# A change to a kernel

A Trainium2 kernel in Tile. Each change is traced through the code before it is run; then its result is given, and at the end why.

## The inputs

From the reference program:

~~~python
D_MODEL = 1024
BATCH = 1
SEQ = 1024
DEPTH = 1
GRID_W = 64
CTX_LEN = 256
RET_HEADS = 8
RET_QK_DIM = 64
RET_V_DIM = 128
RET_QK_WIDTH = RET_HEADS * RET_QK_DIM
RET_V_WIDTH = RET_HEADS * RET_V_DIM
CHUNK = 128
ROPE_BASE = 10000.0
FOURIER_GROUPS = 4
FOURIER_GROUP_DIM = 128
FOURIER_WIDTH = FOURIER_GROUPS * FOURIER_GROUP_DIM
Q_OFF = 0
K_OFF = Q_OFF + RET_QK_WIDTH
V_OFF = K_OFF + RET_QK_WIDTH
G_OFF = V_OFF + RET_V_WIDTH
F_OFF = G_OFF + RET_V_WIDTH
IN_COLS = F_OFF + FOURIER_WIDTH
N_BRANCHES = 2
FFN_DIM = 2816
CONV_W = 3
N_MOD = 6
EPS = 1e-6
kernel_name = "hybrid_retention_fourier_convffn_dit_block"
_drawn_inputs = setup_inputs
def setup_inputs(seed: int = 0) -> dict:
    key = jax.random.key(seed)
    ks = jax.random.split(key, 24)
    def nrm(k, shape, scale):
        return jax.random.normal(k, shape, jnp.float32) * scale
    d = D_MODEL
    base_decay = jnp.log(-jnp.log1p(-(2.0 ** (-5.0 - jnp.arange(RET_HEADS, dtype=jnp.float32)))))
    return {
        "x": nrm(ks[0], (BATCH, SEQ, d), 1.0),
        "c": nrm(ks[1], (BATCH, d), 1.0),
        "ctx": nrm(ks[2], (BATCH, CTX_LEN, d), 1.0),
        "c_ctx": nrm(ks[3], (d,), 1.0),
        "w_mod": nrm(ks[4], (DEPTH, d, N_MOD * d), 0.5 * d ** -0.5),
        "b_mod": nrm(ks[5], (DEPTH, N_MOD * d), 0.01),
        "norm1_w": 1.0 + nrm(ks[6], (DEPTH, d), 0.05),
        "w_in": nrm(ks[7], (DEPTH, d, IN_COLS), d ** -0.5),
        "ret_decay_f": base_decay[None] + nrm(ks[8], (DEPTH, RET_HEADS), 0.1),
        "ret_decay_b": base_decay[None] + nrm(ks[9], (DEPTH, RET_HEADS), 0.1),
        "w_ret_out": nrm(ks[10], (DEPTH, RET_V_WIDTH, d), RET_V_WIDTH ** -0.5),
        "w_four_out": nrm(ks[11], (DEPTH, FOURIER_WIDTH, d), FOURIER_WIDTH ** -0.5),
        "w_branch_gate": nrm(ks[12], (DEPTH, d, N_BRANCHES * d), d ** -0.5),
        "b_branch_gate": nrm(ks[13], (DEPTH, N_BRANCHES * d), 0.01),
        "w_out": nrm(ks[14], (DEPTH, d, d), d ** -0.5),
        "norm2_w": 1.0 + nrm(ks[15], (DEPTH, d), 0.05),
        "w_up": nrm(ks[16], (DEPTH, d, 2 * FFN_DIM), d ** -0.5),
        "conv_w": nrm(ks[17], (DEPTH, CONV_W, 2 * FFN_DIM), CONV_W ** -0.5),
        "conv_b": nrm(ks[18], (DEPTH, 2 * FFN_DIM), 0.01),
        "w_down": nrm(ks[19], (DEPTH, FFN_DIM, d), FFN_DIM ** -0.5),
        "final_norm_w": 1.0 + nrm(ks[20], (d,), 0.05),
    }
def setup_inputs(seed=0):
    import zlib
    import numpy as np
    out = dict(_drawn_inputs(seed))
    spreads = {}
    factors = {'b_mod': 4.894, 'norm1_w': 4.289, 'b_branch_gate': 33.104, 'norm2_w': 3.36, 'conv_b': 8.0}
    for name, (base, spread) in spreads.items():
        noise = np.random.default_rng([zlib.crc32(name.encode()), seed]).standard_normal(out[name].shape)
        drawn = base * np.exp(spread * noise) if base else spread * noise
        out[name] = __import__('jax').numpy.asarray(drawn.astype(out[name].dtype))
    for name, factor in factors.items():
        out[name] = (out[name] * factor).astype(out[name].dtype)
    return out
~~~

## The kernel

This version passes the check below.

~~~python
from contextlib import ExitStack
import concourse.bass as bass
import concourse.tile as tile
from concourse import mybir
from concourse.masks import make_identity
from concourse._compat import with_exitstack
F32 = mybir.dt.float32
F32R = mybir.dt.float32r
I32 = mybir.dt.int32
AF = mybir.ActivationFunctionType
ALU = mybir.AluOpType
PSUM = bass.MemoryType.PSUM
DRAM = bass.MemoryType.DRAM
P = 128
D = 1024
L = 1024
LC = 256
KD = D // P
NT = L // P
H = 8
QK = 64
FF = 2816
NF = FF // P
EPS = 1e-6
GRID_W = 64
T4 = 16
WPRI = 0
ONACT = (1, 1, 0)
MODS = (2, 2, 2, 2)
ONPOOL = (3,5)
SPLIT_U = ((1, 0),)
LOG2E = 1.4426950408889634
MAGIC = 12582912.0
LN2_HI = -0.693359375
LN2_LO = 2.12194440e-4
EXP_C = [1.0, 0.5, 1.0 / 6, 1.0 / 24, 1.0 / 120, 1.0 / 720, 1.0 / 5040]
@with_exitstack
def tile_block(ctx: ExitStack, tc: tile.TileContext, a: dict, out: bass.AP):
    nc = tc.nc
    V, S, T, G = nc.vector, nc.scalar, nc.tensor, nc.gpsimd
    dma = nc.sync.dma_start
    def tt(out, in0, in1, op):
        V.tensor_tensor(out=out, in0=in0, in1=in1, op=op)
    def tsc(out, in0, s1, op0, s2=None, op1=None):
        if op1 is None:
            V.tensor_scalar(out=out, in0=in0, scalar1=s1, scalar2=None, op0=op0)
        else:
            V.tensor_scalar(out=out, in0=in0, scalar1=s1, scalar2=s2, op0=op0, op1=op1)
    def stt(out, in0, s, in1, op0, op1):
        V.scalar_tensor_tensor(out=out, in0=in0, scalar=s, in1=in1, op0=op0, op1=op1)
    ADD, SUB, MUL = ALU.add, ALU.subtract, ALU.mult
    const = ctx.enter_context(tc.tile_pool(name="const", bufs=1))
    wp = ctx.enter_context(tc.tile_pool(name="wp", bufs=2))
    ap = ctx.enter_context(tc.tile_pool(name="ap", bufs=4))
    dr = ctx.enter_context(tc.tile_pool(name="dr", bufs=1, space=DRAM))
    ident = const.tile([P, P], F32, name="ident")
    make_identity(nc, ident)
    silrow = const.tile([P, D], F32, name="silrow")
    modc = const.tile([P, 4, KD], F32, name="modc")
    sel = const.tile([P, 2], F32, name="sel")
    bmodc = const.tile([P, 6, KD], F32, name="bmodc")
    norms = const.tile([P, 2, KD], F32, name="norms")
    a1 = const.tile([P, KD, 2], F32, name="a1")
    b1 = const.tile([P, KD, 2], F32, name="b1")
    a2 = const.tile([P, KD], F32, name="a2")
    b2 = modc[:, 2, :]
    bbg = const.tile([P, 16], F32, name="bbg")
    convw = const.tile([P, 2 * NF, 3], F32, name="convw")
    convb = const.tile([P, 2 * NF], F32, name="convb")
    mhalf = const.tile([P, 4], F32, name="mhalf")
    epsc = const.tile([P, 1], F32, name="epsc")
    ycx = silrow[:, :LC]
    ones = const.tile([P, 256], F32, name="ones")
    V.memset(mhalf, -0.5)
    V.memset(epsc, EPS)
    r_d = dr.tile([H, P, L], F32, name="r_d")
    sr_d = dr.tile([KD, P, L], F32, name="sr_d")
    t_d = dr.tile([KD, P, L], F32, name="t_d")
    g_d = [dr.tile([1, L], F32, name=f"g_d{i}") for i in range(2)]
    def split(hi, lo, src):
        S.copy(hi, src)
        tt(lo, src, hi.bitcast(F32), SUB)
    def wload(w, i, name, scale=None, pool=None):
        hi, lo = ((pool or wp).tile([P, 2048], F32R, tag=f"w{n}", name=f"{name}{i}{n}") for n in ("hi", "lo"))
        for s in range(2):
            raw = wp.tile([P, 1024], F32, tag="wraw", bufs=3, name=f"{name}{i}r{s}")
            dma(raw, w[i, s])
            if scale is not None:
                tt(raw, raw, scale, MUL)
            c = slice(s * 1024, s * 1024 + 1024)
            with tc.high_priority(offset=WPRI):
                split(hi[:, c], lo[:, c], raw)
        return hi, lo
    def wload_k(w, i, name, k=KD, scale=None, pool=None):
        return view(wload(w, i, name, scale, pool), "p (k n) -> p k n", k=k)
    def mm3(o, l, r, first, last):
        T.matmul(o, l[0], r[0], start=first, stop=False)
        T.matmul(o, l[0], r[1], start=False, stop=False)
        T.matmul(o, l[1], r[0], start=False, stop=last)
    def view(w, rest, **kw):
        return tuple(t.rearrange(rest, **kw) for t in w)
    def pick(w, *idx):
        return tuple(t[idx] for t in w)
    ALL = slice(None)
    def blk(i, n=P):
        return slice(i * n, i * n + n)
    pr = [ctx.enter_context(tc.tile_pool(name="pr0", bufs=2, space=PSUM))]
    kps = ctx.enter_context(ExitStack())
    kp = kps.enter_context(tc.tile_pool(name="kp", bufs=1, space=PSUM))
    rcount = [0]
    def mmt(name):
        return pm[0].tile([P, 1024], F32, tag="mm", name=name)
    pm = []
    def rt(name):
        rcount[0] += 1
        return pr[rcount[0] % len(pr)].tile([P, 512], F32, tag="r", name=name)
    def mod_cols(pool, sil, w, j):
        ps = rt(f"m1_{j}p")
        for s in range(2):
            raw = pool.tile([P, 1024], F32, tag="mraw", bufs=8, name=f"m1_{j}r{s}")
            dma(raw, w[j, s])
            for q in range(4):
                T.matmul(ps[32 * q:32 * q + 32, :256], sil[:, 4 * s + q, :], raw[:, blk(q, 256)],
                         start=(s == 0), stop=(s == 1), tile_position=(0, 32 * q))
        rows = pool.tile([P, 256], F32, tag="mrows", bufs=2, name=f"m1_{j}rows")
        S.copy(rows, ps[:, :256])
        pc = ps[:, 256:260]
        for b in range(2):
            T.matmul(pc[:, 2 * b:2 * b + 2], rows[:, blk(b)], sel, start=True, stop=True)
        tsc(a1[:, j, :], pc[:, 0:2], bmodc[:, 0, j:j + 1], ADD, 1.0, ADD)
        tsc(a1[:, j, :], a1[:, j, :], norms[:, 0, j:j + 1], MUL)
        tsc(b1[:, j, :], pc[:, 2:4], bmodc[:, 1, j:j + 1], ADD)
    def mod_dot(i):
        raw = wp.tile([P, 1024], F32, tag="wraw", bufs=3, name=f"mt{i}")
        dma(raw, a["wmT"][i])
        q, j = divmod(i, KD)
        acc = const.tile([P, 2], F32, tag="modh", bufs=2, name=f"mh{i}")
        for h in range(2):
            c = blk(h, 512)
            V.scalar_tensor_tensor(out=raw[:, c], in0=raw[:, c], scalar=1.0, in1=silrow[:, c], op0=MUL, op1=MUL,
                                   accum_out=acc[:, h:h + 1])
        stt(modc[:, q, j:j + 1], acc[:, 0:1], acc[:, 1:2], bmodc[:, 2 + q, j:j + 1], ADD, ADD)
        if j == KD - 1:
            if q == 1:
                stt(a2, modc[:, 1, :], 1.0, norms[:, 1, :], ADD, MUL)
            elif q != 2:
                ps = rt(f"gt{q}")
                T.transpose(out=ps[0:KD, 0:P], in_=modc[:, q, :], identity=ident)
                row = const.tile([KD, P], F32, tag="grow", name=f"gr{q}")
                S.copy(row, ps[0:KD, 0:P])
                dma(g_d[q // 3].rearrange("a (k p) -> (a k) p", p=P), row)
    def t2(pool, name, n=512, dt=F32, tag="t2"):
        return pool.tile([P, 512], dt, tag=tag, bufs=T2[tag], name=name)[:, :n]
    def expo(dst, x, pool, n, shift, lim):
        t1, tr, ti = (t2(pool, f"e{c}", n, dt, "t2b") for c, dt in (("k", F32), ("r", F32), ("i", I32)))
        tsc(x, x, -lim, ALU.max, 88.0, ALU.min)
        tsc(t1, x, LOG2E, MUL, MAGIC, ADD)
        tsc(t1, t1, -MAGIC, ADD)
        stt(tr, t1, LN2_HI, x, MUL, ADD)
        stt(tr, t1, LN2_LO, tr, MUL, ADD)
        tsc(ti, t1, 127.0 + shift, ADD)
        V.tensor_single_scalar(ti, ti, 23, op=ALU.logical_shift_left)
        tsc(t1, tr, EXP_C[6], MUL)
        for c in EXP_C[5::-1]:
            stt(t1, t1, c, tr, ADD, MUL)
        stt(dst, t1, 1.0, ti.bitcast(F32), ADD, MUL)
    def rstd_bc(pool, slices, n, name, y=None):
        ps = rt(f"ss{name}")
        for k in range(KD):
            sq = t2(pool, f"sq{name}{k}", n)
            q = 32 * (k % 4)
            S.activation(sq, slices[k], AF.Square)
            T.matmul(ps[q:q + 32, :n], ones[:, 0:32], sq, start=(k < 4), stop=(k >= 4), tile_position=(0, q))
        part = t2(pool, f"pt{name}", n)
        S.copy(part, ps[:, :n])
        T.matmul(ps[:, :n], ones[:, 128:256], part, start=True, stop=True)
        if y is None:
            y = pool.tile([P, 512], F32, tag="tab", bufs=3, name=f"y{name}")[:, :n]
        u, v = (t2(pool, f"{c}{name}", n) for c in "uv")
        S.activation(y, ps[:, :n], AF.Abs_reciprocal_sqrt, bias=epsc, scale=1.0 / D)
        tsc(v, ps[:, :n], 1.0 / D, MUL, EPS, ADD)
        tt(u, y, y, MUL)
        tt(u, u, v, MUL)
        tsc(u, u, -0.5, MUL, 1.5, ADD)
        tt(y, y, u, MUL)
        return y
    def h_slice(src, y, hi, lo, k, col, on_act):
        m, b = a1[:, k, col:col + 1], b1[:, k, col:col + 1]
        if on_act:
            tt(src, src, y, MUL)
            S.activation(src, src, AF.Identity, bias=b, scale=m)
            split(hi, lo, src)
        else:
            stt(src, src, m, y, MUL, MUL)
            S.activation(hi, src, AF.Identity, bias=b)
            stt(lo, src, b, hi.bitcast(F32), ADD, SUB)
    hT = [tuple(ap.tile([P, KD, 512], F32R, tag="A", name=f"h{t}{n}") for n in "hl") for t in range(2)]
    T2 = {"t2": 5}
    with tc.tile_pool(name="sp", bufs=1) as sp:
        xh = [sp.tile([P, KD, 512], F32, name=f"xh{t}") for t in range(2)]
        ccs = sp.tile([P, KD, 2], F32, name="ccs")
        sil = sp.tile([P, KD, 32], F32, name="sil")
        V.memset(sil, 0.0)
        dma(ccs, a["cc"])
        S.activation(sil[:, :, 0:2], ccs, AF.Silu)
        V.memset(ones[:, 0:128], 1.0)
        V.memset(ones[:, 128:256], 1.0 / 32)
        w0 = [None] * KD
        groups = [(0, slice(0, 256), (0, 1)), (0, slice(256, 512), (2, 3)), (1, slice(0, 512), (4, 5))]
        def load_x(g):
            t, c, _ = groups[g]
            for q in ((0, 1), (2, 3), (4, 5, 6, 7))[g]:
                nk = 4 if g < 2 else 2
                dma(xh[t][:, blk(q % (KD // nk), nk), c], a["xT"][q].rearrange("p (k n) -> p k n", k=nk))
        def x_slices(g):
            t, c, _ = groups[g]
            return [xh[t][:, k, c] for k in range(KD)]
        w0t = [tuple(wp.tile([P, 4, 512], F32R, tag=f"w{n}", name=f"w0{i}{n}") for n in ("hi", "lo")) for i in range(2)]
        def load_w0(q):
            raw = wp.tile([P, 1024], F32, tag="wraw", bufs=3, name=f"w0r{q}")
            dma(raw, a["w_qkv0"][q // 2, q % 2])
            raw = raw.rearrange("p (k n) -> p k n", k=2)
            for k in range(2):
                w0[2 * q + k] = pick(w0t[q // 2], ALL, 2 * (q % 2) + k)
            ks = slice(2 * (q % 2), 2 * (q % 2) + 2)
            split(w0t[q // 2][0][:, ks], w0t[q // 2][1][:, ks], raw)
        def k_step(k, n, ps):
            mm3(ps, pick(hT[n // 4], ALL, k, blk(n % 4)), w0[k], k == 0, k == KD - 1)
        def h_step(g, k):
            t, c, _ = groups[g]
            h_slice(xh[t][:, k, c], ys[g], hT[t][0][:, k, c], hT[t][1][:, k, c], k, 0, ONACT[g])
        def k_steps(g, k):
            for n in groups[g][2]:
                k_step(k, n, psk[n])
        def mod(k):
            if k < KD:
                mod_cols(sp, sil, a["wm1"], k)
                if k % 2 == 0:
                    load_w0(k // 2)
        def rms(g):
            c = groups[g][1]
            return rstd_bc(sp, x_slices(g), c.stop - c.start, f"x{g}")
        psk = [kp.tile([P, 512], F32, name=f"pk{n}") for n in range(6)]
        load_x(0)
        for t, n in ((bmodc, "bmodc"), (norms, "norms"), (sel, "sel")):
            dma(t, a[n])
        ys = [rms(0)]
        mod(0)
        h_step(0, 0)
        k_steps(0, 0)
        load_x(1)
        ys.append(rms(1))
        mod(1)
        h_step(1, 0)
        k_steps(1, 0)
        for g in range(2):
            h_step(g, 1)
            k_steps(g, 1)
        load_x(2)
        mod(2)
        ys.append(rms(2))
        h_step(2, 0)
        for g in range(2):
            h_step(g, 2)
            k_steps(g, 2)
        k_steps(2, 0)
        h_step(2, 1)
        mod(3)
        for k in range(1, KD):
            mod(k + 3)
            if k + 2 < KD:
                h_step(0, k + 2)
                h_step(1, k + 2)
            if k + 1 < KD:
                h_step(2, k + 1)
            if k == 4:
                cs = [sp.tile([P, 4, 256], F32, tag="mraw", bufs=8, name=f"cs{i}") for i in range(2)]
                for i in range(2):
                    dma(cs[i], a["ctxT"][:, 4 * i:4 * i + 4, :])
                rstd_bc(sp, [cs[k // 4][:, k % 4, :] for k in range(KD)], LC, "c", ycx)
            if k > 2:
                k_steps(0, k)
                k_steps(1, k)
            k_steps(2, k)
        psk += [rt(f"pk{n}") for n in (6, 7)]
        for k in range(KD):
            for n in (6, 7):
                k_step(k, n, psk[n])
        wg0 = wload_k(a["w_g"], 0, "wg")
    T2 = {"t2": 4, "t2b": 4}
    with tc.tile_pool(name="rp", bufs=1) as rp:
        def t4(name, shape=(4, 256), dt=F32):
            return rp.tile([P, *shape], dt, tag="t4", bufs=T4, name=name)
        ctt = [t4(f"ctt{i}") for i in range(2)]
        hc = [tuple(t4(f"hc{i}{n}", dt=F32R) for n in "hl") for i in range(2)]
        kcs = t4("kcs", (2, 512))
        s0_all = rp.tile([P, H, P], F32, name="s0_all")
        dec = rp.tile([P, 32], F32, name="dec")
        lg = rp.tile([P, 32], F32, name="lg")
        expc = rp.tile([P, 6], F32, name="expc")
        ropec = rp.tile([P, NT, 2, 32], F32, name="ropec")
        decm = rp.tile([P, 4, P], F32, name="decm")
        sm = rp.tile([P, 56], F32, name="sm")
        smx = rp.tile([P, 56], F32, name="smx")
        for t, n in ((ropec, "ropec"), (dec, "dec"), (expc, "expc"), (decm, "decm")):
            dma(t, a[n])
        for i in range(2):
            dma(ctt[i], a["ctxT"][:, 4 * i:4 * i + 4, :])
        def decay_tables(p):
            x = t2(rp, f"dx{p}", tag="t2b")
            tab = rp.tile([P, 4, P], F32, tag="tab", bufs=1, name=f"tab{p}")
            for i in range(2):
                h = 2 * p + i
                tsc(x[:, blk(i)], decm[:, 0, :], lg[:, h:h + 1], MUL)
                stt(x[:, blk(i)], decm[:, 1, :], lg[:, 8 + h:9 + h], x[:, blk(i)], MUL, ADD)
                tsc(x[:, blk(2 + i)], decm[:, 2 + i, :], lg[:, 24 + 2 * p + i:25 + 2 * p + i], MUL)
            expo(tab.rearrange("p a b -> p (a b)"), x, rp, 512, -3, 84.0)
            for i in range(2):
                stt(tab[:, i, :], ident, 0.125, tab[:, i, :], MUL, ADD)
            return tab
        def in_proj(wk, t, ps):
            for n in range(4):
                for k in range(KD):
                    mm3(ps[:, n, :], pick(hT[t], ALL, k, blk(n)), wk(k), k == 0, k == KD - 1)
        def rope(ps, dst, n0, nt, name):
            pv = ps.rearrange("p n (g two d) -> p n g two d", two=2, d=32)
            qv = dst.rearrange("p n (g two d) -> p n g two d", two=2, d=32)
            c = ropec[:, n0:n0 + nt, 0, :].unsqueeze(2).broadcast_to([P, nt, 4, 32])
            s = ropec[:, n0:n0 + nt, 1, :].unsqueeze(2).broadcast_to([P, nt, 4, 32])
            prod = []
            for i in range(2):
                u, w = [t2(rp, f"ro{name}{i}{j}", P * nt, tag="t2b").rearrange("p (n g d) -> p n g d", n=nt, g=4)
                        for j in range(2)]
                tt(u, pv[:, :, :, 0, :], s if i else c, MUL)
                tt(w, pv[:, :, :, 1, :], c if i else s, MUL)
                prod.append((u, w))
            for i in range(2):
                tt(qv[:, :, :, i, :], *prod[i], ADD if i else SUB)
        def ctx_proj(wk, name):
            ps = rt(name).rearrange("p (n c) -> p n c", n=2)
            for n in range(2):
                for k in range(KD):
                    mm3(ps[:, n, :], pick(hc[k // 4], ALL, k % 4, blk(n)), wk(k), k == 0, k == KD - 1)
            return ps
        def ctx_state(p, wk):
            vc = t2(rp, f"vc{p}").rearrange("p (n c) -> p n c", n=2)
            S.copy(vc, ctx_proj(wk, f"vc{p}"))
            kcfb = t2(rp, f"kcfb{p}").rearrange("p (j h f d) -> p j h f d", j=2, h=2, f=2)
            for j in range(2):
                for f in range(2):
                    c = 16 + 16 * j + 8 * f + 2 * p
                    tt(kcfb[:, j, :, f, :], kcs[:, j, blk(p)].rearrange("p (h d) -> p h d", h=2),
                       sm[:, c:c + 2].unsqueeze(2).broadcast_to([P, 2, QK]), MUL)
            ps = rt(f"s0{p}")
            for i in range(2):
                for j in range(2):
                    T.matmul(ps[:, blk(i)], kcfb[:, j, i].rearrange("p a b -> p (a b)"), vc[:, j, blk(i)],
                             start=(j == 0), stop=(j == 1))
            S.copy(s0_all[:, 2 * p:2 * p + 2, :], ps[:, :256].rearrange("p (h e) -> p h e", h=2))
        def retention(p, qkr, vt, tab, sg):
            kfb = [t4(f"kfb{p}{i}", (NT, P)) for i in range(2)]
            qT = t4(f"qT{p}", (L,))
            kT = t4(f"kT{p}", (L,))
            for i in range(2):
                for t in range(2):
                    for f in range(2):
                        S.mul(kfb[i][:, 4 * t:4 * t + 4, blk(f, QK)], qkr[t][:, :, P + QK * i:P + QK * i + QK],
                              sm[:, 8 * f + 2 * p + i:8 * f + 2 * p + i + 1])
            for i, dst in ((1, kT), (0, qT)):
                for t in range(2):
                    ps = rt(f"tr{p}{t}{i}")
                    for n in range(4):
                        T.transpose(out=ps[:, blk(n)], in_=qkr[t][:, n, blk(i)], identity=ident)
                    S.copy(dst[:, blk(t, 512)], ps)
            qfb, ss = [], []
            for i in range(2):
                h = 2 * p + i
                hp = blk(i, QK)
                qfb.append(t4(f"qfb{h}", (L,)))
                ss.append(t4(f"ss{h}", (NT, P)))
                s = ss[i]
                S.copy(s[0:64, 0, :], s0_all[0:64, h, :])
                S.copy(s[64:128, NT - 1, :], s0_all[64:128, h, :])
                kv = [rt(f"kv{h}{t}") for t in range(2)]
                for n in range(NT):
                    T.matmul(kv[n // 4][:, blk(n % 4)], kfb[i][:, n, :], vt[n // 4][:, n % 4, blk(i)],
                             start=True, stop=True)
                for n in range(NT - 1):
                    stt(s[0:64, n + 1, :], s[0:64, n, :], sm[0:64, 48 + h:49 + h],
                        kv[n // 4][0:64, blk(n % 4)], MUL, ADD)
                    m = NT - 1 - n
                    stt(s[64:128, m - 1, :], s[64:128, m, :], sm[64:128, 48 + h:49 + h],
                        kv[m // 4][64:128, blk(m % 4)], MUL, ADD)
                for f in range(2):
                    tt(qfb[i][blk(f, QK), :].rearrange("p (n c) -> p n c", n=NT),
                       qT[hp, :].rearrange("p (n c) -> p n c", n=NT),
                       tab[hp, 2 + f, :].unsqueeze(1).broadcast_to([QK, NT, P]), MUL)
            for i in range(2):
                for t in range(2):
                    h = 2 * p + i
                    hp = blk(i, QK)
                    sc = rt(f"sc{h}{t}")
                    for n in range(4):
                        c = blk(4 * t + n)
                        T.matmul(sc[:, blk(n)], kT[hp, c], qT[hp, c], start=True, stop=True)
                    pt = t2(rp, f"pt{h}{t}").rearrange("p (n c) -> p n c", n=4)
                    tt(pt, sc.rearrange("p (n c) -> p n c", n=4),
                       tab[:, i, :].unsqueeze(1).broadcast_to([P, 4, P]), MUL)
                    o = rt(f"o{h}{t}")
                    for n in range(4):
                        T.matmul(o[:, blk(n)], pt[:, n, :], vt[t][:, n, blk(i)], start=True, stop=False)
                        T.matmul(o[:, blk(n)], qfb[i][:, blk(4 * t + n)], ss[i][:, 4 * t + n, :],
                                 start=False, stop=True)
                    st = rp.tile([P, 4, 6], F32, tag="st", bufs=2, name=f"st{h}{t}")
                    mv = rp.tile([P, 4, 2], F32, tag="mv", bufs=2, name=f"mv{h}{t}")
                    rs = rp.tile([P, 4], F32, tag="rst", bufs=2, name=f"rst{h}{t}")
                    nm = rp.tile([P, 4], F32, tag="nm", bufs=2, name=f"nm{h}{t}")
                    for n in range(4):
                        V.bn_stats(st[:, n, :], o[:, blk(n)])
                        V.bn_aggr(mv[:, n, :], st[:, n, :])
                    tsc(rs, mv[:, :, 1], EPS, ADD)
                    G.tensor_tensor(out=rs, in0=rs, in1=mhalf, op=ALU.pow)
                    stt(nm, mv[:, :, 0], -1.0, rs, MUL, MUL)
                    on = t2(rp, f"on{h}{t}").rearrange("p (n c) -> p n c", n=4)
                    for n in range(4):
                        S.activation(on[:, n, :], o[:, blk(n)], AF.Identity, bias=nm[:, n:n + 1],
                                     scale=rs[:, n:n + 1])
                    ot = rt(f"ot{h}{t}")
                    for n in range(4):
                        T.transpose(out=ot[:, blk(n)], in_=on[:, n, :], identity=ident)
                    ro = t2(rp, f"rr{h}{t}")
                    tt(ro, ot, sg[i][:, blk(t, 512)], MUL)
                    dma(r_d[h][:, blk(t, 512)], ro)
        def gate_proj(p, w):
            sg = []
            for i in range(2):
                ps = mmt(f"g{p}{i}")
                for t in range(2):
                    for k in range(KD):
                        mm3(ps[:, blk(t, 512)], pick(w, ALL, k, blk(i)), pick(hT[t], ALL, k), k == 0, k == KD - 1)
                sg.append(t4(f"sg{p}{i}", (L,)))
                S.activation(sg[i], ps, AF.Silu)
            return sg
        def qkv_tiles(p):
            return [t4(f"qkr{p}{t}") for t in range(2)], [t4(f"v{p}{t}") for t in range(2)]
        qkr, vt = qkv_tiles(0)
        for n in range(NT):
            ps = psk[n].rearrange("p (n c) -> p n c", n=1)
            t, c = n // 4, slice(n % 4, n % 4 + 1)
            S.copy(qkr[t][:, c, :], ps[:, :, 0:256])
            S.copy(vt[t][:, c, :], ps[:, :, 256:512])
            if n % 4 == 3:
                rope(qkr[t], qkr[t], 4 * t, 4, f"0{t}")
        kps.close()
        pm.append(ctx.enter_context(tc.tile_pool(name="pm", bufs=2, space=PSUM)))
        pr.append(ctx.enter_context(tc.tile_pool(name="pr1", bufs=2, space=PSUM)))
        cs = [ctt[k // 4][:, k % 4, :] for k in range(KD)]
        for k in range(KD):
            h_slice(cs[k], ycx, hc[k // 4][0][:, k % 4, :], hc[k // 4][1][:, k % 4, :], k, 1, True)
        expo(lg, dec, rp, 32, 0, 87.0)
        tsc(lg, lg, -1.0, MUL)
        for f in range(2):
            tsc(smx[:, blk(f, 8)], lg[:, blk(f, 8)], expc[:, f:f + 1], MUL)
            for i in range(2):
                tsc(smx[:, 16 + 16 * i + 8 * f:24 + 16 * i + 8 * f], lg[:, blk(f, 8)],
                    expc[:, 2 + 2 * i + f:3 + 2 * i + f], MUL)
        tsc(smx[:, 48:56], lg[:, 16:24], float(P), MUL)
        expo(sm, smx, rp, 56, 0, 87.0)
        tab = decay_tables(0)
        sg = gate_proj(0, wg0)
        for i in range(2):
            w = wload_k(a["w_kc"], i, "wkc")
            S.copy(kcs[:, :, blk(i, 256)], ctx_proj(lambda k: pick(w, ALL, k), f"kc{i}"))
        for p in range(4):
            w = wload_k(a["w_v"], p, "wvc")
            ctx_state(p, lambda k: pick(w, ALL, k))
        dma(silrow, a["crow"].partition_broadcast(P))
        S.activation(silrow, silrow, AF.Silu)
        mods = list(range(4 * KD))
        def run_mods(n):
            for _ in range(min(n, len(mods))):
                mod_dot(mods.pop(0))
        retention(0, qkr, vt, tab, sg)
        for p in range(1, 4):
            qkr, vt = qkv_tiles(p)
            w = wload_k(a["w_qk"], p - 1, "wqk")
            for t in range(2):
                ps = mmt(f"qk{p}{t}").rearrange("p (n c) -> p n c", n=4)
                in_proj(lambda k: pick(w, ALL, k), t, ps)
                S.copy(qkr[t], ps)
                rope(qkr[t], qkr[t], 4 * t, 4, f"{p}{t}")
            w = wload_k(a["w_v"], p, "wv")
            for t in range(2):
                ps = mmt(f"v{p}{t}").rearrange("p (n c) -> p n c", n=4)
                in_proj(lambda k: pick(w, ALL, k), t, ps)
                S.copy(vt[t], ps)
            tab = decay_tables(p)
            run_mods(MODS[0])
            sg = gate_proj(p, wload_k(a["w_g"], p, "wg"))
            run_mods(MODS[1])
            retention(p, qkr, vt, tab, sg)
        for t, n in ((bbg, "bbg"), (convw, "convw"), (convb, "convb")):
            dma(t, a[n])
        def gate(w, js, cs, ss, name):
            pss = [mmt(f"{name}{c}") for c in cs]
            for t in range(2):
                for j, ps in zip(js, pss):
                    for k in range(KD):
                        mm3(ps[:, blk(t, 512)], pick(w, ALL, k, blk(j)), pick(hT[t], ALL, k), k == 0, k == KD - 1)
            for c, ps, s in zip(cs, pss, ss):
                S.activation(s, ps, AF.Sigmoid, bias=bbg[:, c:c + 1])
        for i in range(4):
            w = wload_k(a["w_bg"], i, "wbr")
            for j in range(2):
                s = t4(f"sr{2 * i + j}", (L,))
                gate(w, (j,), (2 * i + j,), (s,), "gr")
                dma(sr_d[2 * i + j], s)
                run_mods(MODS[2])
    with tc.tile_pool(name="zp", bufs=1) as zp, tc.tile_pool(name="fp", bufs=1) as fp:
        z = tuple(zp.tile([P, 4, L], F32R, name=f"z{n}") for n in "hl")
        fourc = zp.tile([P, 2304], F32, name="fourc")
        cdft = zp.tile([P, 256], F32, name="cdft")
        dma(fourc, a["fourc"])
        dma(cdft, a["cdft"])
        def fourier(g, ps):
            f = fp.tile([P, L], F32, tag="f", name=f"f{g}")
            S.copy(f, ps)
            eo = fp.tile([P, L], F32, tag="eo", name=f"eo{g}")
            e, o = eo[:, :512], eo[:, 512:]
            tt(e, f[:, :512], f[:, 512:], ADD)
            tt(o, f[:, :512], f[:, 512:], SUB)
            F = fp.tile([P, L], F32, tag="F", name=f"F{g}")
            for op, c in ((SUB, 1), (ADD, 256)):
                tt(F[:, c:c + 255], o[:, 1:256], o[:, 511:256:-1], op)
            S.copy(F[:, 0:1], o[:, 0:1])
            S.copy(F[:, 511:512], o[:, 256:257])
            tt(F[:, 768:1024], e[:, 0:256], e[:, 256:512], ADD)
            d = f[:, 0:256]
            tt(d, e[:, 0:256], e[:, 256:512], SUB)
            for op, c in ((SUB, 513), (ADD, 640)):
                tt(F[:, c:c + 127], d[:, 1:128], d[:, 255:128:-1], op)
            S.copy(F[:, 512:513], d[:, 0:1])
            S.copy(F[:, 767:768], d[:, 128:129])
            X = fp.tile([P, 10, P], F32, tag="X", name=f"X{g}")
            C, SN = cdft[:, 0:128], cdft[:, 128:256]
            for lo, blocks in ((0, [(0, C), (1, C), (2, SN), (3, SN)]), (4, [(4, C), (5, SN)]),
                               (6, [(6, cdft), (7, cdft)])):
                pc = rt(f"X{g}{lo}")
                c = 0
                for b, m in blocks:
                    n = m.shape[1]
                    T.matmul(pc[:, c:c + n], F[:, blk(b)], m, start=True, stop=True)
                    c += n
                V.tensor_copy(X[:, lo:lo + c // P, :], pc[:, :c].rearrange("p (b n) -> p b n", n=P))
            po, pe = rt(f"zo{g}"), rt(f"ze{g}")
            for i in range(2):
                T.matmul(po[:, 0:256], X[:, i, :], fourc[:, blk(i, 256)], start=(i == 0), stop=(i == 1))
            for i in range(2):
                T.matmul(po[:, 256:512], X[:, 2 + i, :], fourc[:, blk(2 + i, 256)], start=(i == 0), stop=(i == 1))
            T.matmul(pe[:, 0:128], X[:, 4, :], fourc[:, 1024:1152], start=True, stop=True)
            T.matmul(pe[:, 128:256], X[:, 5, :], fourc[:, 1152:1280], start=True, stop=True)
            for i in range(4):
                T.matmul(pe[:, 256:512], X[:, 6 + i, :], fourc[:, 1280 + 256 * i:1536 + 256 * i],
                         start=(i == 0), stop=(i == 3))
            q = fp.tile([P, 384], F32, tag="q", bufs=1, name=f"q{g}")
            S.copy(q[:, 0:256], po[:, 256:512])
            S.copy(q[:, 256:384], pe[:, 128:256])
            zf = fp.tile([P, L], F32, tag="zf", bufs=1, name=f"zf{g}")
            tt(zf[:, 1:512:2], po[:, 0:256], q[:, 0:256], SUB)
            tt(zf[:, 1023:512:-2], po[:, 0:256], q[:, 0:256], ADD)
            tt(zf[:, 2:511:4], pe[:, 0:128], q[:, 256:384], SUB)
            tt(zf[:, 1022:513:-4], pe[:, 0:128], q[:, 256:384], ADD)
            S.copy(zf[:, 0:1024:4], pe[:, 256:512])
            split(z[0][:, g, :], z[1][:, g, :], zf)
        for i in range(2):
            w = wload_k(a["w_f"], i, "wf")
            for j in range(2):
                ps = mmt(f"f{i}{j}")
                for t in range(2):
                    for k in range(KD):
                        mm3(ps[:, blk(t, 512)], pick(w, ALL, k, blk(j)), pick(hT[t], ALL, k), k == 0, k == KD - 1)
                fourier(2 * i + j, ps)
        wfo = None
        for i in range(4):
            w = wload_k(a["w_bg"], 4 + i, "wbf")
            if i % 2 == 0:
                wfo = wload_k(a["w_four"], i // 2, "wfo", 4, pool=zp)
            ss = [fp.tile([P, L], F32, tag="s", bufs=2, name=f"s{2 * i + j}") for j in range(2)]
            if i == 3:
                gate(w, (0, 1), (14, 15), ss, "gf")
            for j in range(2):
                m = 2 * i + j
                if i < 3:
                    gate(w, (j,), (8 + m,), (ss[j],), "gf")
                ps = mmt(f"fo{m}")
                for t in range(2):
                    for k in range(4):
                        mm3(ps[:, blk(t, 512)], pick(wfo, ALL, k, blk(m % 4)), pick(z, ALL, k, blk(t, 512)),
                            k == 0, k == 3)
                tt(ss[j], ss[j], ps, MUL)
                dma(t_d[m], ss[j])
                run_mods(MODS[3])
    def load_r(t):
        r = tuple(ap.tile([P, KD, 512], F32R, tag="A", name=f"r{t}{n}") for n in "hl")
        for q in range(4):
            raw = wp.tile([P, 1024], F32, tag="wraw", bufs=3, name=f"rraw{t}{q}")
            raw = raw.rearrange("p (h n) -> p h n", h=2)
            hs = slice(2 * q, 2 * q + 2)
            dma(raw, r_d[hs, :, blk(t, 512)].rearrange("h p n -> p h n"))
            split(r[0][:, hs, :], r[1][:, hs, :], raw)
        return r
    cp = ctx.enter_context(tc.tile_pool(name="cp", bufs=1))
    acc = [cp.tile([P, 4, L], F32, name=f"acc{t}") for t in range(2)]
    h2 = []
    def sum_sq(junk, src, ss, i):
        S.activation(junk, src, AF.Square, accum_out=ss[:, i:i + 1])
    def rms_rstd(ss):
        tt(ss[:, 0:1], ss[:, 0:1], ss[:, 1:2], ADD)
        tsc(ss[:, 0:1], ss[:, 0:1], 1.0 / D, MUL, EPS, ADD)
        G.tensor_tensor(out=ss[:, 0:1], in0=ss[:, 0:1], in1=mhalf[:, 0:1], op=ALU.pow)
        return ss[:, 0:1]
    def ssq(name):
        return const.tile([P, 2], F32, tag="ssq", bufs=8, name=f"ssq{name}")
    with tc.tile_pool(name="mp", bufs=2) as mp, tc.tile_pool(name="bp", bufs=2) as bp:
        g1 = mp.tile([P, L], F32, tag="g1", bufs=1, name="g1")
        dma(g1, g_d[0].partition_broadcast(P))
        r = load_r(0)
        for t in range(2):
            y = tuple((ap if t == 0 else bp).tile([P, KD, 512], F32R, tag="A" if t == 0 else "B", name=f"y{t}{n}")
                      for n in "hl")
            for i in range(4):
                w = wload_k(a["w_ret"], i, f"wr{t}")
                sr = mp.tile([P, 2, 512], F32, tag="xn", bufs=4, name=f"sr{t}{i}")
                tf = mp.tile([P, 2, 512], F32, tag="xn", bufs=4, name=f"tf{t}{i}")
                ms = slice(2 * i, 2 * i + 2)
                dma(sr, sr_d[ms, :, blk(t, 512)].rearrange("m p n -> p m n"))
                dma(tf, t_d[ms, :, blk(t, 512)].rearrange("m p n -> p m n"))
                ps = mmt(f"re{t}{i}").rearrange("p (m n) -> p m n", m=2)
                for j in range(2):
                    for k in range(KD):
                        mm3(ps[:, j, :], pick(w, ALL, k, blk(j)), pick(r, ALL, k), k == 0, k == KD - 1)
                for j in (slice(0, 2),) if i < 3 else (slice(0, 1), slice(1, 2)):
                    tt(sr[:, j], sr[:, j], ps[:, j], MUL)
                    tt(sr[:, j], sr[:, j], tf[:, j], ADD)
                    ys = slice(2 * i + j.start, 2 * i + j.stop)
                    split(y[0][:, ys, :], y[1][:, ys, :], sr[:, j])
            for n in range(4):
                dma(acc[t][:, n, :], a["xn"][4 * t + n])
            for i in range(4):
                w = wload_k(a["w_out"], i, f"wo{t}")
                if t == 0 and i == 2:
                    r = load_r(1)
                ps = mmt(f"wo{t}{i}").rearrange("p (n c) -> p n c", n=4) if i < 3 else None
                gb = g1[:, blk(i, 256)].unsqueeze(1)
                for n in range(4):
                    pn = ps[:, n, :] if i < 3 else rt(f"wo{t}{i}{n}")[:, :256]
                    for k in range(KD):
                        mm3(pn, pick(y, ALL, k, blk(n)), pick(w, ALL, k), k == 0, k == KD - 1)
                    if i == 3:
                        d = acc[t][:, n, blk(i, 256)]
                        tmp = mp.tile([P, L], F32, tag="xn", bufs=4, name=f"xt{t}{i}{n}")[:, :256]
                        tt(tmp, pn, g1[:, blk(i, 256)], MUL)
                        tt(d, d, tmp, ADD)
                        sum_sq(pn, d, sqs[n], 1)
                if i < 3:
                    tmp = mp.tile([P, 4, 256], F32, tag="xn", bufs=4, name=f"xt{t}{i}")
                    d = acc[t][:, :, blk(i, 256)]
                    tt(tmp, ps, gb.broadcast_to([P, 4, 256]), MUL)
                    tt(d, d, tmp, ADD)
                if i == 2:
                    sqs = [ssq(f"b{t}{n}") for n in range(4)]
                    junk = mp.tile([P, L], F32, tag="xn", bufs=4, name=f"junk{t}")
                    for n in range(4):
                        sum_sq(junk[:, 0:768], acc[t][:, n, 0:768], sqs[n], 0)
            h2.append(tuple(ap.tile([P, KD, 512], F32R, tag="A", name=f"h2{t}{n}") for n in "hl"))
            dg = mp.tile([P, 4, P], F32, tag="dg", bufs=1, name=f"dg{t}")
            for n in range(4):
                tsc(dg[:, n, :], ident, rms_rstd(sqs[n]), MUL)
            ps = rt(f"rb{t}")
            T.matmul(ps, ones[:, 0:128], dg.rearrange("p n c -> p (n c)"), start=True, stop=True)
            rb = mp.tile([P, 512], F32, tag="rb", bufs=1, name=f"rb{t}")
            S.copy(rb, ps)
            for k in range(KD):
                ps = rt(f"tr{t}{k}")
                for n in range(4):
                    T.transpose(out=ps[:, blk(n)], in_=acc[t][:, n, blk(k)], identity=ident)
                hf = mp.tile([P, 512], F32, tag="rraw", bufs=2, name=f"h2f{t}{k}")
                hi, lo = h2[t][0][:, k, :], h2[t][1][:, k, :]
                stt(hf, ps, a2[:, k:k + 1], rb, MUL, MUL)
                S.activation(hi, hf, AF.Identity, bias=b2[:, k:k + 1])
                stt(lo, hf, b2[:, k:k + 1], hi.bitcast(F32), ADD, SUB)
    with tc.tile_pool(name="ff", bufs=2) as ff:
        g2 = ff.tile([P, L], F32, tag="g2", bufs=1, name="g2")
        fnw = ff.tile([P, L], F32, tag="fnw", bufs=1, name="fnw")
        dma(g2, g_d[1].partition_broadcast(P))
        dma(fnw, a["fnw"].partition_broadcast(P))
        pts = []
        def down(q):
            last = q == NF // 2 - 1
            w = wload_k(a["w_down"], q, "wd", 2, scale=g2)
            for n in range(NT):
                src = acc[n // 4][:, n % 4, :]
                ss = ssq(f"f{n}") if last else None
                for c in range(2):
                    ps = rt(f"d{q}{n}{c}")
                    for k in range(2):
                        mm3(ps, pick(pts[q], ALL, k, blk(n)), pick(w, ALL, k, blk(c, 512)), k == 0, k == 1)
                    d = src[:, blk(c, 512)]
                    tt(d, d, ps, ADD)
                    if last:
                        sum_sq(ps, d, ss, c)
                if last:
                    rs = rms_rstd(ss)
                    ot = ff.tile([P, L], F32, tag="t", bufs=5, name=f"out{n}")
                    for c in ((0, 1024),) if n < NT - 2 else ((0, 512), (512, 1024)):
                        c = slice(*c)
                        if n in ONPOOL:
                            S.mul(ot[:, c], src[:, c], rs)
                            G.tensor_tensor(out=ot[:, c], in0=ot[:, c], in1=fnw[:, c], op=MUL)
                        else:
                            stt(ot[:, c], src[:, c], rs, fnw[:, c], MUL, MUL)
                        dma(out[blk(n), c], ot[:, c])
        for i in range(NF):
            w = wload_k(a["w_up"], i, "wu")
            u = []
            for j in range(2):
                c = i + NF * j
                if (i, j) in SPLIT_U:
                    halves = [rt(f"u{i}{j}{t}") for t in range(2)]
                    pss = [(halves[t], 512 * t, 512) for t in range(2)]
                else:
                    ps = mmt(f"u{i}{j}")
                    halves = [ps[:, blk(t, 512)] for t in range(2)]
                    pss = [(ps, 0, L)]
                for t in range(2):
                    for k in range(KD):
                        mm3(halves[t], pick(w, ALL, k, blk(j)), pick(h2[t], ALL, k), k == 0, k == KD - 1)
                tl = ff.tile([P, L], F32, tag="t", bufs=5, name=f"t{i}{j}")
                for ps, o, n in pss:
                    S.activation(tl[:, o:o + n], ps, AF.Identity, bias=convb[:, c:c + 1], scale=convw[:, c, 1:2])
                for ps, o, n in pss:
                    e = min(o + n, L - 1)
                    stt(tl[:, o + 1:e + 1], ps[:, 0:e - o], convw[:, c, 0:1], tl[:, o + 1:e + 1], MUL, ADD)
                    b = max(o - 1, 0)
                    stt(tl[:, b:o + n - 1], ps[:, b + 1 - o:n], convw[:, c, 2:3], tl[:, b:o + n - 1], MUL, ADD)
                u.append(tl)
            S.activation(u[0], u[0], AF.Gelu_apprx_tanh)
            tt(u[0], u[0], u[1], MUL)
            if i % 2 == 0:
                pt = tuple(ff.tile([P, 2, L], F32R, tag=f"p{n}", name=f"p{i}{n}") for n in "hl")
            split(pt[0][:, i % 2, :], pt[1][:, i % 2, :], u[0])
            if i % 2 == 1:
                pts.append(pt)
                if i > 1:
                    down(i // 2 - 1)
        down(NF // 2 - 1)
def _layouts(x, c, ctx, c_ctx, w_mod, b_mod, norm1_w, w_in, ret_decay_f, ret_decay_b, w_ret_out, w_four_out,
             w_branch_gate, b_branch_gate, w_out, norm2_w, w_up, conv_w, conv_b, w_down, final_norm_w):
    import numpy as np
    f32 = np.float32
    C = np.ascontiguousarray
    def cols(w, idx):
        kt = w.shape[0] // P
        s = w[:, idx].reshape(kt, P, len(idx)).transpose(1, 0, 2).reshape(P, 2, -1)
        return s.transpose(1, 0, 2)
    def chunks(w, groups):
        return C(np.stack([cols(w, g) for g in groups]))
    def rng(a, n):
        return np.arange(a, a + n)
    o = {}
    xs, cx = x[0], ctx[0]
    xT = xs.T.reshape(KD, P, 2, 512).transpose(2, 1, 0, 3)
    x0 = xT[0].reshape(P, 2, 4, 2, 256).transpose(3, 1, 0, 2, 4).reshape(4, P, 1024)
    x1 = xT[1].reshape(P, 4, 1024).transpose(1, 0, 2)
    o["xT"] = C(np.concatenate([x0, x1]))
    o["xn"] = C(xs.reshape(NT, P, D))
    o["ctxT"] = C(cx.T.reshape(KD, P, LC).transpose(1, 0, 2))
    o["cc"] = C(np.stack([c[0], c_ctx], -1).reshape(KD, P, 2).transpose(1, 0, 2))
    wm, bm = w_mod[0], b_mod[0]
    pair = lambda i0, i1: [np.concatenate([rng(i0 * D + P * j, P), rng(i1 * D + P * j, P)]) for j in range(KD)]
    o["wm1"] = chunks(wm, pair(1, 0))
    o["wmT"] = C(wm.reshape(D, 6, KD, P)[:, [2, 4, 3, 5]].transpose(1, 2, 3, 0).reshape(4 * KD, P, D))
    o["crow"] = C(c[0:1])
    bs = bm.reshape(6, KD, P)
    o["bmodc"] = C(bs[[1, 0, 2, 4, 3, 5]].transpose(2, 0, 1))
    o["norms"] = C(np.stack([norm1_w[0], norm2_w[0]]).reshape(2, KD, P).transpose(2, 0, 1))
    o["fnw"] = C(final_norm_w[None])
    wi = w_in[0]
    ko, vo, go, fo = 512, 1024, 2048, 3072
    qk = [np.concatenate([rng(P * p, P), rng(ko + P * p, P)]) for p in range(4)]
    qkv0 = np.concatenate([qk[0], rng(vo, 256)])
    o["w_qkv0"] = C(np.stack([cols(wi[512 * i:512 * i + 512], qkv0) for i in range(2)]))
    o["w_qk"] = chunks(wi, qk[1:])
    o["w_v"] = chunks(wi, [rng(vo + 256 * p, 256) for p in range(4)])
    o["w_g"] = chunks(wi, [rng(go + 256 * p, 256) for p in range(4)])
    o["w_f"] = chunks(wi, [rng(fo + 256 * i, 256) for i in range(2)])
    o["w_kc"] = chunks(wi, [rng(ko + 256 * i, 256) for i in range(2)])
    o["w_bg"] = chunks(w_branch_gate[0], [rng(256 * i, 256) for i in range(8)])
    o["bbg"] = C(b_branch_gate[0].reshape(16, P).T)
    o["w_ret"] = chunks(w_ret_out[0], [rng(256 * i, 256) for i in range(4)])
    o["w_four"] = chunks(w_four_out[0], [rng(512 * i, 512) for i in range(2)])
    o["w_out"] = chunks(w_out[0], [rng(256 * i, 256) for i in range(4)])
    o["w_up"] = chunks(w_up[0], [np.concatenate([rng(P * i, P), rng(FF + P * i, P)]) for i in range(NF)])
    o["w_down"] = C(w_down[0].reshape(NF // 2, 2, P, D))
    o["convw"] = C(conv_w[0].T.reshape(2 * NF, P, 3).transpose(1, 0, 2))
    o["convb"] = C(conv_b[0].reshape(2 * NF, P).T)
    df, db = ret_decay_f[0], ret_decay_b[0]
    dec = np.empty((P, 32), f32)
    dec[:, 0:8], dec[:, 8:16] = df, db
    dec[:64, 16:24], dec[64:, 16:24] = df, db
    for h in range(H):
        r = slice(64 * (h % 2), 64 * (h % 2) + 64)
        dec[r, 24 + 2 * (h // 2)], dec[r, 25 + 2 * (h // 2)] = df[h], db[h]
    o["dec"] = dec
    s = np.arange(P)
    l = np.arange(LC).reshape(2, P)
    o["expc"] = C(np.stack([127 - s, s, 255 - l[0], l[0], 255 - l[1], l[1]], -1).astype(f32))
    d = s[None, :] - s[:, None]
    one = np.ones((P, 1))
    o["decm"] = C(np.stack([np.maximum(d, 0), np.maximum(-d, 0), one * (s + 1), one * (128 - s)], 1).astype(f32))
    t = np.arange(L)
    inv = (f32(10000.0) ** (-np.arange(16, dtype=f32) / f32(16))).astype(f32)
    ang = np.concatenate([(t // GRID_W).astype(f32)[:, None] * inv, (t % GRID_W).astype(f32)[:, None] * inv], 1)
    cs = np.stack([np.cos(ang), np.sin(ang)], 1).astype(f32)
    o["ropec"] = C(cs.reshape(NT, P, 2, 32).transpose(1, 0, 2, 3))
    def dft(ll, kk, n, fn):
        return fn(2 * np.pi * ((ll[:, None] * kk[None, :]) % n) / n)
    sc = 1.0 / np.sqrt(1024.0 * 128.0)
    j, m = 2 * np.arange(256) + 1, 2 * np.arange(128) + 1
    l0, q = np.arange(256), np.arange(256)
    sp = lambda w: [w[:128], w[128:]]
    four = sp(dft(l0, j, 1024, np.cos)) + sp(dft(l0 + 1, j, 1024, np.sin)) \
        + [dft(s, m, 512, np.cos), dft(s + 1, m, 512, np.sin)] \
        + [w for u, v in zip(sp(dft(l0, q, 256, np.cos)), sp(-dft(l0, q, 256, np.sin))) for w in (u, v)]
    o["fourc"] = C((np.concatenate(four, 1) * sc).astype(f32))
    o["cdft"] = C(np.concatenate([dft(s, s, 128, np.cos), dft(s, s, 128, np.sin)], 1).astype(f32))
    sel = np.zeros((P, 2), f32)
    sel[0::32, 0] = 1
    sel[1::32, 1] = 1
    o["sel"] = sel
    return o
def kernel(**inputs):
    import numpy as np
    import concourse.bacc as bacc
    from concourse.bass_utils import run_bass_kernel_spmd
    arrays = _layouts(**{k: np.asarray(v) for k, v in inputs.items()})
    nc = bacc.Bacc("TRN2", target_bir_lowering=False, num_devices=1)
    aps = {n: nc.dram_tensor(n, v.shape, mybir.dt.from_np(v.dtype), kind="ExternalInput").ap()
           for n, v in arrays.items()}
    out = nc.dram_tensor("out", (L, D), F32, kind="ExternalOutput").ap()
    with tile.TileContext(nc, schedule_with_timeline_sim=True) as tc:
        tile_block(tc, aps, out)
    r = run_bass_kernel_spmd(nc, [arrays], core_ids=[0])
    return r.results[0]["out"].reshape(1, L, D)
~~~

## The check

Each version is built for the chip and then run in the instruction-level simulator with its race detector on. The run must end, and the outputs must be finite and agree with the reference within bounds. A version can fail by a data race, a semaphore race, a deadlock, NaN or inf, wrong values, a read of memory that it has not written, or a refusal by the build. The simulator fills memory that was never written with NaN and refuses most reads of bytes that still belong to an earlier tile. Tile gives a tile its slot at its first write; tiles of one tag take their slots in the order in which the code first writes them, while other ready work may be reordered; a deadlock over slots is found when the kernel is built.

## Change 1, to the kernel above

~~~diff
--- before.py
+++ after.py
@@ -23,7 +23,7 @@
 NF = FF // P
 EPS = 1e-6
 GRID_W = 64
-T4 = 16
+T4 = 17
 WPRI = 0
 ONACT = (1, 1, 0)
 MODS = (2, 2, 2, 2)
@@ -287,7 +287,7 @@
             for n in (6, 7):
                 k_step(k, n, psk[n])
         wg0 = wload_k(a["w_g"], 0, "wg")
-    T2 = {"t2": 4, "t2b": 4}
+    T2 = {"t2": 3, "t2b": 3}
     with tc.tile_pool(name="rp", bufs=1) as rp:
         def t4(name, shape=(4, 256), dt=F32):
             return rp.tile([P, *shape], dt, tag="t4", bufs=T4, name=name)
~~~

### Trace

1. The diff in order.
- Hunk 1: `T4 = 16` becomes 17. This is the buffer count of tag `t4` in pool `rp`, with tiles of 4 KiB per partition.
- Hunk 2: `T2` goes from 4 and 4 to 3 and 3. `t2` reads it as `bufs=T2[tag]`, so tags `t2` and `t2b` in `rp` each lose one slot of 512 fp32 (2 KiB per partition).
- No name, operand, bank or index is altered.

2. Space in `rp`: `t4` grows 16*4096 = 65536 to 17*4096 = 69632 bytes, +4096. `t2` falls 8192 to 6144, and `t2b` falls 8192 to 6144, together -4096. The net is 0 bytes, so the footprint is that of the version that fits.

3. Does the extra `t4` slot create an ordering fault? First writes of `t4` tiles keep their order, and one more slot only loosens each wait. A reused slot still waits for the earlier tile's accessors. This closes on `bufs=T4`.

4. Tag `t2`. In `ctx_state`, `vc` and `kcfb` are live together: two slots. `kcfb`'s writes and the matmuls into `s0` need no third. In `retention`, `pt` is written, read by the `o` matmuls, then `on` is written and read by the transposes into `ot`, then `ro` is written and sent by `dma(r_d[h]...)`. With h=0, t=0: pt, on and rr take three slots. The next `pt` waits for the first `pt`'s matmuls, which need only `o`, `qfb`, `ss` and `vt`, all earlier. None holds another while waiting for a later one. Three suffice.

5. Tag `t2b` in `expo` from `decay_tables`. `x` takes slot 0, `t1` slot 1, `tr` slot 2. Is `ti` a fourth live tile? The slot comes at first write, `tsc(ti, t1, 127.0 + shift, ADD)`. The last read of `x` is `stt(tr, t1, LN2_HI, x, MUL, ADD)`, two instructions earlier. `x` is thus free and `ti` takes slot 0. The calls `expo(lg, dec, ...)` and `expo(sm, smx, ...)` bring an `x` outside the tag: three tiles. All close with three slots.

6. Tag `t2b` in `rope`. The first loop writes four tiles before any is consumed: i=0 `tt(u, pv[:, :, :, 0, :], ...)` and `tt(w, pv[:, :, :, 1, :], ...)`, then i=1 the same, each kept by `prod.append((u, w))`. The consumers stand in a second loop, `tt(qv[:, :, :, i, :], *prod[i], ADD if i else SUB)`. First trip, tile t=0: u0 slot 0, w0 slot 1, u1 slot 2. w1 finds no slot. It can start only when u0 or w0 is released, and both are last read by the SUB, which is later in code.

7. Can the SUB run ahead of w1? Every call is in place: `rope(qkr[t], qkr[t], 4 * t, 4, ...)`, so `pv` and `qv` are views of one tile. The SUB writes half 0 of each 64-column group; u1 reads half 0 and must precede it, which is possible. w1 reads half 1 of the same groups. Byte for byte the SUB and w1 are disjoint: columns 0..31, 64..95 and so on, against 32..63, 96..127.

8. What decides is the dependency record on `qkr[t]`. If strided accesses are compared element by element, the SUB is ready work, passes w1, frees u0 and w0, and w1 then takes slot 0. If they are compared by covering range, the halves interleave and overlap: the SUB must follow w1's read, w1 must follow the release of u0, and that release must follow the SUB. That is a closed cycle. The tracker's code is not printed, and the Trainium skill does not say how fine it is.

9. The same pattern comes at t=1 and for p=1..3 with `rope(qkr[t], qkr[t], 4 * t, 4, f"{p}{t}")`, so the first rope meets it. With the old count of 4, u0, w0, u1 and w1 each had a slot, and no order could close a cycle.

10. Values: if the SUB may pass w1, the results stay exact, since w1's half 1 is untouched until the ADD, which reads u1 and w1. Wrong values or races are therefore not expected.

11. Forecast: the space sum, tag `t2` and `expo` all close. The only exposure is `rope`, four live `t2b` tiles against three slots, released only by an in-place write into the tile that the blocked fourth write still has to read. A slot deadlock found at build is the likelier end; a pass remains possible if disjoint strided halves count as independent.

Verdict before the run: it deadlocks (chance of passing: 40 in 100).

### Result

The version passed the check.

## Why change 1 passed

A near version deadlocked:

~~~text
DeadlockException: Deadlock detected!
Tile ro0010_795 (needed by I-797, InstTensorTensor from kernel.py::43) is waiting for a slot of tag 't2b' of pool 'rp' (bufs=2); all of that tag's slots are held by ro0000_791, ro0001_792.
Tile vc3_1379 (needed by I-1380, InstMatmult from kernel.py::97) is waiting for a slot of tag 'r' of pool 'pr1' (bufs=2); all of that tag's slots are held by vc1_1235, vc2_1307.
Tile v10_1954 (needed by I-1955, InstMatmult from kernel.py::97) is waiting for a slot of tag 'mm' of pool 'pm' (bufs=2); all of that tag's slots are held by qk10_1728, qk11_1836.
[cut]
~~~

From that version to this one:

~~~diff
--- before.py
+++ after.py
@@ -288,5 +288,5 @@
                 k_step(k, n, psk[n])
         wg0 = wload_k(a["w_g"], 0, "wg")
-    T2 = {"t2": 4, "t2b": 2}
+    T2 = {"t2": 3, "t2b": 3}
     with tc.tile_pool(name="rp", bufs=1) as rp:
         def t4(name, shape=(4, 256), dt=F32):
~~~

The tightest place is `rope`, which wants four `t2b` tiles against three slots. `u` and `w` of i=0 take two and `u` of i=1 takes the third; `w` of i=1 finds none. The combination `tt(qv[:, :, :, i, :], *prod[i], ADD if i else SUB)` with i=0 needs only the first pair. It overwrites half 0, whose readers, the products on `pv[:, :, :, 0, :]`, are the two `u` writes, and both have slots. The waiting `w` reads `pv[:, :, :, 1, :]`, other elements. So the subtraction can go ahead, release two slots and let `w` in. That the build accepted three slots shows it was not held behind that read.

With `"t2b": 2` the message names `ro0010_795` waiting, slots held by `ro0000_791` and `ro0001_792`. The name is `ro{name}{i}{j}`: `u` of i=1. It reads half 0, which the subtraction overwrites in place, so the subtraction must follow it, yet the slots it needs are freed only by the subtraction. That is a true cycle.

The deciding rule comes from the code plus the message: where no other slot of the tag can come free, a tile of a tag that waits must not be a reader of what its slot's releaser, later in the code, overwrites. Space is unchanged between the versions: 4+2 and 3+3 slots of 2048 bytes.

On a chip. No chip run of this version is shown, and a pass in the simulator leaves that open.

The trace in hindsight. Step 11 went wrong. Step 7 had already established that the subtraction and `w` of i=1 touch columns 0..31 and 32..63 of each 64, so no data dependency joins them. Step 8 rightly left open whether the build compares element by element or "by covering range"; step 11 let the second case carry the forecast, without any line to support it, and called the deadlock likelier. The printed code shows that the accesses are disjoint, and the pass shows that the build did not hold one behind the other: `pv[:, :, :, 1, :]` against `qv[:, :, :, 0, :]`. Other ready work may be reordered ahead of a tile that waits for a slot, and the subtraction is not a first write of `t2b`.

The rest holds on recount: `t4` +4096 bytes and the two tags -4096; three `t2` slots for `pt`, `on`, `rr`; in `expo`, `x` is last read before `ti` is first written. Step 5's count also shows that three is the least `expo` can use: `t1`, `tr` and `ti` overlap. Failure there with two slots is likely, but not run separately.

To carry over. When a tag's slot count is cut below the tiles one in-place helper writes, find the instruction that frees the oldest slot and ask whether it overwrites elements that the waiting write still has to read: where no other slot of the tag can come free, same elements close a cycle; disjoint strided halves here did not.
